# Two-layer conditioned decoder: convolution, spatial gating, sparse paged attention, feed-forward

A Trainium2 kernel in Tile, and a series of changes to it. Each change is traced through the code, then its result is given.

The kernel keeps activations as tiles of 128 partitions and takes its large SBUF tiles from `Slots`, a first-in first-out list of 46 ids, each of which is a tag of pool `sb` with one buffer; nine of the ids form `ring` for streamed weights. Weights and activations are split into a float32r high part and a remainder, and TensorE accumulates the products in PSUM. During startup and `even`, the class `Units` loads sixteen cache units and compresses each in two halves. `prompt_attention` runs 32 units of four heads, interleaves the scores of one unit with the values of the unit before, and fits the steps of `sample_attention` between them. All semaphores are generated from the tracked accesses to tiles; `get` and `put` in the code decide which tiles follow each other in a slot.

## The inputs

The reference program's inputs, by name, type and shape:

~~~text
x_prompt: float32 [1, 1024, 1024]
x_sample: float32 [8, 1, 1024]
state_conv: float32 [1, 8, 30, 512]
cache_cmp_k: float32 [1, 80, 128, 4, 64]
cache_cmp_v: float32 [1, 80, 128, 4, 64]
cache_sel_k: float32 [1, 80, 128, 4, 64]
cache_sel_v: float32 [1, 80, 128, 4, 64]
state_win_k: float32 [1, 8, 512, 4, 64]
state_win_v: float32 [1, 8, 512, 4, 64]
page_table: int32 [8, 8]
c_prompt: float32 [1, 1024]
c_sample: float32 [8, 1024]
ada_w: float32 [2, 1024, 6144]
ada_b: float32 [2, 6144]
norm_mix_g: float32 [2, 1024]
norm_ffn_g: float32 [2, 1024]
ffn_w1: float32 [2, 1024, 4096]
ffn_w2: float32 [2, 4096, 1024]
even_w_in: float32 [1, 1024, 2048]
even_w_out: float32 [1, 1024, 1024]
conv_w: float32 [1, 31, 512]
conv_b: float32 [1, 512]
conv_ln_g: float32 [1, 512]
conv_ln_b: float32 [1, 512]
sgu_ln_g: float32 [1, 512]
sgu_ln_b: float32 [1, 512]
sgu_w: float32 [1, 4, 128, 128]
sgu_b: float32 [1, 4, 128]
odd_w_in: float32 [1, 1024, 2608]
odd_w_out: float32 [1, 1024, 1024]
cmp_pe_k: float32 [1, 32, 64]
cmp_w1_k: float32 [1, 32, 64, 128]
cmp_w2_k: float32 [1, 128, 64]
cmp_pe_v: float32 [1, 32, 64]
cmp_w1_v: float32 [1, 32, 64, 128]
cmp_w2_v: float32 [1, 128, 64]
final_norm_g: float32 [1024]
~~~

## The kernel

This version passes the check below. Parts that the changes do not touch are left out, as marked.

~~~python
from collections import deque
from contextlib import ExitStack
from itertools import count
import concourse.bass as bass
import concourse.tile as tile
from concourse import mybir
FT = mybir.dt.float32
FR = mybir.dt.float32r
I32 = mybir.dt.int32
AF = mybir.ActivationFunctionType
OP = mybir.AluOpType
AX = mybir.AxisListType
P = 128
D = 1024
KT = 8
S = 1024
B = 8
T = S + B
CH = 344
NSLOT = 46
NRING = 9
SW = 1056
EPS = 1e-6
STEPS, QT3 = 3, 3
SKIP = ()
ORD = [(0, 7, 1, 6, 2, 5, 3, 4)] * 3 + [(0, 7, 1, 6, 2, 5, 4, 3)]
CHUNKS = [(0, 344, 344), (344, 688, 344), (688, 1024, 336)]
START = "lplppprrxlpyarprllApprarprslrAapsprplarAsrprlprApprmlmprmpr"
class Slots:
    def __init__(self, pool, ids):
        self.pool = pool
        self.free = deque(ids)
        self.at = {}
    def get(self, name, dt=FT, shape=None):
        i = self.free.popleft()
        t = self.pool.tile([P, SW] if shape is None else shape, dt, name=name, tag=f"s{i}",
                           padded_shape=None)
        self.at[id(t)] = (i, t)
        return t
    def put(self, *tiles):
        for t in tiles:
            if isinstance(t, (list, tuple)):
                self.put(*t)
            else:
                self.free.append(self.at.pop(id(t))[0])
def body(tc, I, O, ctx):
    nc = tc.nc
    pe, act, dve, pool, sp = nc.tensor, nc.scalar, nc.vector, nc.gpsimd, nc.sync
    cst = ctx.enter_context(tc.tile_pool(name="cst", bufs=1))
    sb = ctx.enter_context(tc.tile_pool(name="sb", bufs=1))
    adp = tc.alloc_tile_pool(name="adp", bufs=1, reuse_waits="tile")
    ps_pool = [tc.alloc_tile_pool(name="psa", bufs=1, space=bass.MemoryType.PSUM)]
    sl = Slots(sb, range(NSLOT - NRING))
    ring = Slots(sb, range(NSLOT - NRING, NSLOT))
    def mmps(name="mm"):
        return ps_pool[0].tile([P, 512], FT, name=name, tag="mm", bufs=6)
    def auxps(name="aux"):
        return ps_pool[0].tile([P, 512], FT, name=name, tag="aux", bufs=2)
    def load_small(name, shape, pl=cst):
        t = pl.tile(shape, FT, name="c_" + name)
        act.dma_start(t, I[name])
        return t
    cT = load_small("cT", [P, KT, 32], adp)
    ptab = cst.tile([1, 64], I32, name="ptab")
    sp.dma_start(ptab, I["page_table"])
    sel = load_small("sel", [P, 18], adp)
    eps_t = cst.tile([P, 1], FT, name="eps_t")
    dve.memset(eps_t, EPS)
    ones_d = cst.tile([P, P], FT, name="ones_d")
    dve.memset(ones_d, 1.0 / D)
    ones_h = cst.tile([P, P], FT, name="ones_h")
    dve.memset(ones_h, 1.0 / 512)
    xs = cst.tile([P, KT, B], FT, name="xs")
    ys = cst.tile([P, KT, B], FT, name="ys")
# ... lines 75 to 85 left out
    ada = [cst.tile([P, 48, 9], FT, name=f"ada{l}") for l in range(2)]
    scl = [[cst.tile([P, KT, 9], FT, name=f"scl{l}{i}") for i in range(2)] for l in range(2)]
    def ada_raw(l, j, k, pl):
        raw = pl.get("adaw")
        sp.dma_start(raw[:, :1024], I["ada_w"][l, j, k])
        return raw
    def ada_mm(p, k, ws):
        for a in range(2):
            for i in range(2):
                g = 2 * a + i
                pe.matmul(p[32 * g:32 * g + 32, :], sT[:, k + i, :], ws[i][:, a * 512:(a + 1) * 512],
                          start=k == 0, stop=k == KT - 2)
    def ada_end(l, j, p):
        s = adp.tile([P, 512], FT, name="adas", tag="adas")
        act.activation(s, p, AF.Copy)
        q = auxps("padat")
        for i in range(4):
            pe.matmul(q[:, i * 18:i * 18 + 18], s[:, i * 128:i * 128 + 128], sel, start=True, stop=True)
        js = slice(j * 8, j * 8 + 8)
        dve.tensor_add(ada[l][:, js, :].rearrange("p (a i) b -> p i a b", i=4),
                       q[:, :72].rearrange("p (i a b) -> p i a b", i=4, a=2),
                       ada_b[:, l, js].rearrange("p (a i) -> p i a", i=4)[:, :, :, None].to_broadcast([P, 4, 2, 9]))
        if j in (1, 4):
            ada_scale(l, j // 3)
    half_p = [None]
    def ada_load(l, j, h, pl):
        return l, j, h, [ada_raw(l, j, k, pl) for k in range(4 * h, 4 * h + 4)], pl
    def ada_half(a):
        l, j, h, ws, pl = a
        if h == 0:
            half_p[0] = mmps("pada")
        for n in (0, 2):
            ada_mm(half_p[0], 4 * h + n, ws[n:n + 2])
        pl.put(ws)
        if h == 1:
            ada_end(l, j, half_p[0])
    def ada_steps(vectors, pl):
        todo = [(l, j, k) for l, j in vectors for k in range(0, KT, 2)]
        def fetch(l, j, k):
            return [ada_raw(l, j, k + i, pl) for i in range(2)]
        ws = fetch(*todo[0])
        for n, (l, j, k) in enumerate(todo):
            if k == 0:
                p = auxps("pada")
            ada_mm(p, k, ws)
            pl.put(ws)
            if n < len(todo) - 1:
                ws = fetch(*todo[n + 1])
            else:
                ring.free.extend(pl.free)
            if k == KT - 2:
                ada_end(l, j, p)
            yield
    def ada_scale(l, i):
        g = (gmix, gffn)[i]
        dve.scalar_tensor_tensor(scl[l][i], ada[l][:, 24 * i + 8:24 * i + 16, :], 1.0,
                                 g[:, l, :, None].to_broadcast([P, KT, 9]), op0=OP.add, op1=OP.mult)
    def split(raw, hi, lo, eng=None):
        act.activation(hi, raw, AF.Copy)
        (eng or dve).tensor_sub(lo, raw, hi)
    def granule(src, width=1024, eng=None, name="w"):
        raw = ring.get(name + "r")
        sp.dma_start(raw[:, :width], src)
        hi, lo = ring.get(name + "h", FR), ring.get(name + "l", FR)
        split(raw[:, :width], hi[:, :width], lo[:, :width], eng or pool)
        ring.put(raw)
        return hi, lo
    class Norm:
        def __init__(self, l, i, pl=None):
            self.l, self.i, self.pl = l, i, pl or sl
            self.acc, self.sq, self.rs, self.t = (self.pl.get(n) for n in ("nacc", "nsq", "nrs", "nt"))
            self.n = self.m = 0
        def piece(self, tile, n, w):
            return tile[:, (n % 3) * CH:(n % 3) * CH + w]
        def chunk(self, c):
            self.stat(c)
            self.apply(c)
        def stat(self, c):
            c0, c1, w = CHUNKS[c]
            a = self.acc[:, c0:c0 + CH]
            act.activation(a[:, :w], x[0][:, c0:c1], AF.Square)
            for k in range(1, KT):
                s = self.piece(self.sq, self.n, w)
                self.n += 1
                act.activation(s, x[k][:, c0:c1], AF.Square)
                dve.tensor_add(a[:, :w], a[:, :w], s)
            if c == 2:
                s = self.piece(self.sq, self.n, 64)
                self.n += 1
                xf = xs.rearrange("p k b -> p (k b)")
                dve.tensor_mul(s, xf, xf)
                dve.reduce_sum(a[:, w:w + B], s.rearrange("p (k b) -> p b k", k=KT), axis=AX.X)
            q = auxps("pn")
            pe.matmul(q[:, :CH], ones_d, a, start=True, stop=True)
            r = self.rs[:, c0:c0 + CH]
            act.activation(r, q[:, :CH], AF.Sqrt, bias=eps_t)
            dve.reciprocal(r, r)
        def apply(self, c):
            c0 = CHUNKS[c][0]
            r = self.rs[:, c0:c0 + CH]
            if self.l is None:
                self.out(c, r)
            else:
                self.mod(c, r)
            if c == 2:
                self.pl.put(self.acc, self.sq, self.rs, self.t)
        def mod(self, c, r):
            c0, c1, w = CHUNKS[c]
            sc, sh = scl[self.l][self.i], ada[self.l][:, 24 * self.i:24 * self.i + 8, :]
            if c == 2:
                ts = self.acc[:, :64].rearrange("p (k b) -> p k b", k=KT)
                dve.tensor_mul(ts, xs, r[:, None, w:w + B].to_broadcast([P, KT, B]))
                dve.tensor_mul(ts, ts, sc[:, :, 1:9])
                dve.tensor_add(ts, ts, sh[:, :, 1:9])
            for k in range(KT):
                if c == 2:
                    act.activation(hh[k][:, S:T], ts[:, k, :], AF.Copy)
                    dve.tensor_sub(hl[k][:, S:T], ts[:, k, :], hh[k][:, S:T])
                t = self.piece(self.t, self.m, w)
                self.m += 1
                dve.scalar_tensor_tensor(t, x[k][:, c0:c1], sc[:, k, 0:1], r[:, :w], op0=OP.mult, op1=OP.mult)
                act.activation(hh[k][:, c0:c1], t, AF.Identity, bias=sh[:, k, 0:1])
                if k in (2, 5):
                    pool.tensor_scalar(t, t, sh[:, k, 0:1], None, op0=OP.add)
                    pool.tensor_sub(hl[k][:, c0:c1], t, hh[k][:, c0:c1])
                else:
                    dve.scalar_tensor_tensor(hl[k][:, c0:c1], t, sh[:, k, 0:1], hh[k][:, c0:c1], op0=OP.add,
                                             op1=OP.subtract)
# ... lines 214 to 251 left out
    def resid_s(l, gi):
        dve.tensor_mul(ys, ys, ada[l][:, gi:gi + 8, 1:9])
        dve.tensor_add(xs, xs, ys)
    def out_proj(l, wname, ks, norm):
        for c in range(3):
            for mt in range(8):
                wh, wl = granule(I[wname][mt])
                pt = {c: mmps()}
                dense(pt, wh, wl, hh, hl, ks, 0, (c,))
                ring.put(wh, wl)
                resid(l, 16, mt, pt[c], c, True)
            if c == 2:
                resid_s(l, 16)
            norm.chunk(c)
    def ffn(l, nxt, fill):
        fr = sl.get("ffr")
        cnt = [0]
        NS = 8
# ... lines 270 to 288 left out
        def f2(s):
# ... lines 290 to 301 left out
            else:
                sl.put(fr)
                norm = Norm(*nxt)
                for c in range(3):
# ... lines 306 to 313 left out
                    if c == 2:
                        resid_s(l, 40)
                    norm.chunk(c)
            sl.put(us)
        pts = lead([I["ffn_w1"][l, mt] for mt in range(2)], ("f0", "f1"))
# ... lines 319 to 327 left out
    def even(half):
# ... lines 329 to 334 left out
        C = [sl.get(f"C{i}") for i in range(4)]
        sgs = cst.tile([P, B], FT, name="sgs")
        todo = deque()
        def conv_ops(i, A):
            o = C[i][:, :S]
            def tap(j):
                if j == 0:
                    dve.tensor_scalar(o, A[:, 0:S], conv_w[:, i, 0:1], cvec[:, 0, i:i + 1], op0=OP.mult, op1=OP.add)
                else:
                    dve.scalar_tensor_tensor(o, A[:, j:j + S], conv_w[:, i, j:j + 1], o, op0=OP.mult, op1=OP.add)
            for j in range(31):
                todo.append(lambda j=j: tap(j))
        def pump(n):
            for _ in range(min(n, len(todo))):
                todo.popleft()()
        As = [sl.get("A") for _ in range(3)]
        for i in range(4):
            pump(len(todo) - 62)
            A = As[i % 3]
            dve.memset(A[:, :30], 0.0)
            gh, gl = granule(I["even_in"][4 + i])
            pg = [mmps("pg") for _ in range(3)]
            dense(pg, gh, gl, hh, hl, range(KT), 0, (0, 1, 2))
            ring.put(gh, gl)
            for c, (c0, c1, w) in enumerate(CHUNKS):
                act.activation(A[:, 30 + c0:30 + c1], pg[c][:, :w], AF.Sigmoid)
                if c == 2:
                    act.activation(sgs, pg[c][:, w:w + B], AF.Sigmoid)
            pump(8)
            half()
            half()
            ah, al = granule(I["even_in"][i])
            pa = [mmps("pa") for _ in range(3)]
            dense(pa, ah, al, hh, hl, range(KT), 0, (0, 1, 2))
            ring.put(ah, al)
            for c, (c0, c1, w) in enumerate(CHUNKS):
                dve.tensor_mul(A[:, 30 + c0:30 + c1], A[:, 30 + c0:30 + c1], pa[c][:, :w])
                if c == 2:
                    dve.tensor_mul(win[:, i, :, 30], pa[c][:, w:w + B], sgs)
            pool.dma_start(O[2][i], A[:, S:S + 30])
            conv_ops(i, A)
            pump(4)
            half()
            half()
            pump(8)
        while half():
            pass
        pool.dma_start(O[3], win[:, :, :, 1:31])
        todo.append(lambda: sl.put(As))
        t = sl.get("wt")
        for i in range(4):
            tv = t[:, (i % 4) * 248:(i % 4) * 248 + 248].rearrange("p (b j) -> p b j", b=B)
            dve.tensor_mul(tv, win[:, i], conv_w[:, i, None, :].to_broadcast([P, B, 31]))
            dve.reduce_sum(C[i][:, S:T], tv, axis=AX.X)
            dve.tensor_scalar(C[i][:, S:T], C[i][:, S:T], cvec[:, 0, i:i + 1], None, op0=OP.add)
        sl.put(wins, t)
        lngs, ws = sl.get("lng"), sl.get("ws")
        lng = lngs[:, :1024].rearrange("p (a d) -> p a d", a=2)
        act.dma_start(lng, I["sgu_ln"][None].to_broadcast([P, 2, 512]))
        wsT = ws[:, :512].rearrange("p (a d) -> p a d", a=4)
        act.dma_start(wsT, I["sgu_wT"])
        w00 = cst.tile([P, 4], FT, name="w00")
        act.dma_start(w00, I["sgu_wT"][0:1, :, 0].to_broadcast([P, 4]))
        for g in range(4):
            pool.affine_select(wsT[:, g, :], wsT[:, g, :], pattern=[[1, P]], compare_op=OP.is_ge, fill=0.0, base=0,
                               channel_multiplier=-1)
        bs = ws[:, 512:1024].rearrange("p (a d) -> p a d", a=4)
        act.dma_start(bs, I["sgu_b"][None].to_broadcast([P, 4, P]))
        vecs = deque((j, h) for j in range(2, 5) for h in range(2))
        U = [sl.get(f"U{i}") for i in range(4)]
        for i in range(4):
            wh, wl = granule(I["even_in"][8 + i])
            aw = ada_load(0, *vecs.popleft(), sl)
            pu = [mmps("pu") for _ in range(3)]
            dense(pu, wh, wl, hh, hl, range(KT), 0, (0, 1, 2))
            ring.put(wh, wl)
            for c in range(3):
                act.activation(U[i][:, c * CH:(c + 1) * CH], pu[c][:, :CH], AF.Gelu_apprx_tanh)
            pump(5)
            ada_half(aw)
        sm, sq, rs = sl.get("lsm"), sl.get("lsq"), sl.get("lrs")
        def conv_norm(c):
# ... lines 417 to 435 left out
        def conv_silu(c):
            cc = slice(c * CH, (c + 1) * CH)
            for i in range(4):
                act.activation(C[i][:, cc], C[i][:, cc], AF.Silu, bias=cvec[:, 2, i:i + 1], scale=cvec[:, 1, i:i + 1])
            for i in range(4):
                split(C[i][:, cc], hh[i][:, cc], hl[i][:, cc])
        V = []
        st = cst.tile([P, 9, 6], FT, name="vst")
        mv = cst.tile([P, 9, 2], FT, name="vmv")
        vr = cst.tile([P, 9], FT, name="vr")
# ... lines 446 to 467 left out
        def vat(t):
            return V[t // 2][:, (t % 2) * 512:(t % 2) * 512 + 512]
# ... lines 470 to 479 left out
        def u_split(c):
            cc = slice(c * CH, (c + 1) * CH)
            for g in range(4):
                split(U[g][:, cc], hh[4 + g][:, cc], hl[4 + g][:, cc])
        for t0 in (0, 3, 6):
# ... lines 485 to 507 left out
            if t0 == 6:
# ... lines 509 to 511 left out
                gs = cst.tile([P, 4, B], FT, name="gs")
# ... lines 513 to 519 left out
    def cmp_weights(kv, eng=None):
        first = kv not in cmp_bias
        if first:
            pt = cst.tile([P, 16], FT, name=f"pe{kv}")
            act.dma_start(pt, I["cmp_pe"][kv])
            cmp_bias[kv] = cst.tile([P, 1], FT, name=f"peb{kv}")
# ... lines 526 to 555 left out
    def compress(w, bias, ch, g):
        q = mmps("pc")
        for jh in range(2):
            compress_half(q, w, ch[jh], jh)
        act.activation(g, q[:, :256], AF.Gelu_apprx_tanh, bias=bias)
# ... lines 561 to 563 left out
    def gather(dst, src, i, q=None):
        q = q or sp
        mine = gathers.setdefault(id(q), [])
        with ExitStack() as st:
            if len(mine) >= 8:
                st.enter_context(tc.issue_after(mine[-8].ins))
            v = q.value_load(ptab[0:1, i:i + 1], min_val=0, max_val=79)
        mine.append(q.dma_start(dst, src[bass.ds(v, 1)].rearrange("o p x -> (o p) x")))
    class Units:
        def __init__(self):
            self.left = deque((kv, b) for kv in range(2) for b in range(B))
            self.raw, self.ch, self.now = deque(), deque(), None
            self.ws, self.res = [None, None], [None, None]
        def load(self, queues=None):
            if self.left:
                kv, b = self.left.popleft()
                queues = queues or (sp,)
                raw = [sl.get("graw") for _ in range(2)]
                for pg in range(8):
                    gather(raw[pg // 4][:, (pg % 4) * 256:(pg % 4) * 256 + 256],
                           I["cache_cmp"][:, :, kv * 256:(kv + 1) * 256], b * 8 + pg, queues[pg % len(queues)])
                self.raw.append([kv, b, raw, 0])
        def prep(self, eng=None):
            if not self.raw:
                return
            u = self.raw[0]
            kv, b, raw, jh = u
            if b == 0 and jh == 0:
                if self.ch:
                    return
                self.ws[kv], self.res[kv] = cmp_weights(kv, eng), sl.get("cres")
            hi, lo = sl.get("ch", FR), sl.get("cl", FR)
            for t in (hi, lo):
                (eng or dve).memset(t[:, 1024:1026].bitcast(FT), 0.0)
            for h in range(2):
                src = raw[h][:, :1024].rearrange("p (g j x c) -> p j x g c", g=4, j=2, c=8)[:, jh]
                dh = hi[:, :1024].rearrange("p (x g c) -> p x g c", g=8, c=8)[:, :, h * 4:h * 4 + 4, :]
                dl = lo[:, :1024].rearrange("p (x g c) -> p x g c", g=8, c=8)[:, :, h * 4:h * 4 + 4, :]
                split(src, dh, dl, eng)
            self.ch.append((kv, b, jh, hi, lo))
            u[3] = 1
            if jh == 1:
                sl.put(raw)
                self.raw.popleft()
        def run(self):
            if not self.ch:
                return False
            kv, b, jh, hi, lo = self.ch.popleft()
            w, bias = self.ws[kv]
            if jh == 0:
                self.q = mmps("pc")
            compress_half(self.q, w, (hi, lo), jh)
            sl.put(hi, lo)
            if jh == 1:
                unit_end(kv, b, self.q, w, bias, self.res[kv])
            return True
    def unit_end(kv, b, q, w, bias, res):
        g = cst.tile([P, 256], FT, name="cg", tag="cg")
# ... lines 622 to 644 left out
    gates = cst.tile([P, 9, 48], FT, name="gates")
# ... lines 646 to 678 left out
    def project(R):
# ... lines 680 to 682 left out
        R["ks"] = cst.tile([P, 2, 2, B], FT, name="ks")
        R["cks"] = cst.tile([P, 4, B], FT, name="cks")
        R["qs"] = cst.tile([P, 2, 2, 4, B], FT, name="qs")
        def tile3(mt, name):
            wh, wl = granule(I["odd_in"][mt])
            pt = [mmps(name) for _ in range(3)]
            dense(pt, wh, wl, hh, hl, range(KT), 0, (0, 1, 2))
            ring.put(wh, wl)
            return pt
# ... lines 692 to 798 left out
    def topk_bias(out, score, nb, m8, mr):
        dve.max(m8, score)
        dve.match_replace(mr, m8, score, -2.0)
        dve.tensor_scalar(out, mr, -2.0, -1e30, op0=OP.not_equal, op1=OP.mult)
    od = tc.dram_tile([KT, P, S], FT, name="od")
    def prompt_attention(R, psb):
# ... lines 805 to 807 left out
        act.dma_start(cc[:, :832], I["ccx"])
        cmpb = cc[:, :512].rearrange("p (t n) -> p t n", t=8)
        mask0 = cc[:, 512:576]
        nf = cc[:, 576:704].rearrange("p (t a n) -> p t a n", t=4, a=2)
        kcx, vcx = R["kcx"], R["vcx"]
        cnt = [0]
        sample = deque(sample_attention(R, lambda: psb.tile([P, 512], FT, name="sa", tag="sa")))
        def spsum():
            return psb.tile([P, 2, 512], FT, name="S", tag="S", bufs=2)
        nop = [0]
        def obank():
            nop[0] += 1
            second = nop[0] % 2 == 0 and R.get("osT") is not None
            return psb.tile([P, 512], FT, name="op", tag="sa" if second else "O")
        def load_k(kv):
            K = {}
            for w in (1, 0):
                for m in range(2):
                    t = sl.get("K", FR)
                    sp.dma_start(t[:, :S].bitcast(FT),
                                 kd[w, m, kv].rearrange("a r t -> (a r) t")[None].to_broadcast([2, 64, S]))
                    K[w, m] = t
            return K
        def load_q(n):
            (kv, qt), i = order[n], n % 2
            if i == 0:
                qpc[:] = [sl.get("q", FR), sl.get("pc")]
            q, pc = qpc[0][:, i * 512:i * 512 + 512], qpc[1][:, i * 512:i * 512 + 512]
            ts = slice(qt * P, (qt + 1) * P)
            sp.dma_start(pc[:, 256:].rearrange("p (g t) -> p g t", g=2),
                         qp[kv, :, :, :, :, ts].rearrange("a h r g t -> (a h r) g t"))
            sp.dma_start(q.rearrange("p (g t) -> p g t", g=4).bitcast(FT),
                         qd[kv, :, :, :, :, ts].rearrange("m h r g t -> (m h r) g t"))
            return q, pc, list(qpc)
        class Unit:
            def __init__(self, n, K, q, om):
                (self.kv, self.qt), self.pos = order[n], n % 8
                kv, qt, self.K, self.om = self.kv, self.qt, K, om
                q, self.pcs, self.held = q
                self.qr = [q[:, g * P:(g + 1) * P] for g in range(4)]
                self.gt = gates[:, qt, kv * 12:kv * 12 + 12].rearrange("p (g b) -> p g b", b=3)
                self.t0 = max(0, qt - 4)
                self.nw = qt - self.t0 + 1
                self.slots = [[], []]
                self.p = [[], []]
                self.bsl = None
            def compressed(self):
                kv, qt, gt = self.kv, self.qt, self.gt
                qu = self.pcs[:, 256:]
                sm = small.tile([P, 120], FT, name="sm", tag="sm", bufs=3)
                scv = spsum()[:, :, :P].rearrange("p a (g n) -> p a g n", g=2)
                for g in (0, 2, 1, 3):
                    rows = slice(g // 2 * 64, g // 2 * 64 + 64)
                    pe.matmul(scv[:, g // 2, g % 2, :], qu[rows, g % 2 * P:g % 2 * P + P], kcx[rows, kv * 64:(kv + 1) * 64],
                              start=True, stop=True)
                pc = self.pc = self.pcs[:, :256].rearrange("p (g n) -> p g n", g=4)
                dve.tensor_add(pc.rearrange("p (a g) n -> p a g n", a=2), scv,
                               cmpb[:, qt, None, None, :].to_broadcast([P, 2, 2, 64]))
                mx, sme, rg = sm[:, 0:4], sm[:, 4:8], sm[:, 8:12]
                dve.reduce_max(mx, pc, axis=AX.X)
                dve.tensor_scalar(mx, mx, -0.125, None, op0=OP.mult)
                for g in range(4):
                    act.activation(pc[:, g], pc[:, g], AF.Exp, bias=mx[:, g:g + 1], scale=0.125,
                                   accum_out=sme[:, g:g + 1])
                if qt == 0:
                    dve.tensor_mul(pc, pc, mask0[:, None, :].to_broadcast([P, 4, 64]))
                    dve.reduce_sum(sme, pc, axis=AX.X)
                dve.tensor_scalar(sme, sme, 1e-30, None, op0=OP.max)
                dve.reciprocal(rg, sme)
                dve.tensor_mul(pc, pc, rg[:, :, None].to_broadcast([P, 4, 64]))
                self.bias = ca[:, (7 - qt) * P:1024]
                if qt >= 4:
                    nb = 2 * qt + 2
                    pps = sm[:, 52:118]
                    dve.memset(pps[:, 0:1], 0.0)
                    dve.reduce_sum(pps[:, 1:65], pc.rearrange("p g n -> p n g"), axis=AX.X)
                    imp, m8, mr = sm[:, 12:28], sm[:, 28:36], sm[:, 36:52]
                    dve.reduce_sum(imp, pps[:, 1:65].rearrange("p (j i) -> p j i", i=4), axis=AX.X)
                    dve.tensor_add(imp, imp, pps[:, 0:64].rearrange("p (j i) -> p j i", i=4)[:, :, 0])
                    dve.tensor_mul(imp, imp, nf[:, qt - 4, 0])
                    dve.tensor_add(imp, imp, nf[:, qt - 4, 1])
                    topk_bias(mr, imp, 16, m8, mr)
                    self.bsl = sl.get("bias")
                    nk = (qt + 1) * P
                    pool.tensor_tensor(self.bsl[:, :nk].rearrange("p (j i) -> p j i", i=64),
                                      mr[:, :nb, None].to_broadcast([P, nb, 64]),
                                      self.bias.rearrange("p (j i) -> p j i", i=64), op=OP.add)
                    self.bias = self.bsl[:, :nk]
                pool.tensor_mul(pc, pc, gt[:, :, 0:1].to_broadcast([P, 4, 64]))
            def score(self, w, g):
                if w:
                    nk, k0, bias = self.nw * P, self.t0 * P, cb[:, (5 - self.nw) * P:640]
                else:
                    nk, k0, bias = (self.qt + 1) * P, 0, self.bias
                two = nk > 512
                hw = nk // 2 if two else nk
                if g == 0:
                    sm2 = small.tile([P, 16], FT, name="sm2", tag="sm2", bufs=4)
                    self.sm2 = [sm2[:, 4 * i:4 * i + 4] for i in range(4)]
                mx, nm, sme, rg = self.sm2
                if two or g % 2 == 0:
                    self.st = spsum()
                    self.slots[w].append(sl.get("p"))
                st, a0 = self.st, 0 if two else g % 2
                for m in range(2):
# ... lines 913 to 924 left out
                act.activation(p, p, AF.Exp, bias=nm[:, g:g + 1], scale=0.125, accum_out=sme[:, g:g + 1])
                self.p[w].append(p)
                if g == 3:
                    dve.tensor_scalar(sme, sme, 1e-30, None, op0=OP.max)
# ... lines 929 to 938 left out
            def scores(self):
                return [lambda w=w, g=g: self.score(w, g) for w in (1, 0) for g in range(4)]
            def values(self):
                steps = ([("c", 0, 0)] + [("w", j, self.t0 + j) for j in range(self.nw)]
                         + [("s", j, j) for j in range(self.qt + 1)])
                return [lambda n=n, s=s: self.value(n, len(steps), *s) for n, s in enumerate(steps)]
            def value(self, n, total, kind, j, kt):
# ... lines 946 to 949 left out
                tp = psb.tile([P, 4, P], FT, name="tp", tag="tp", bufs=2)
# ... lines 951 to 968 left out
                if n % 2 == 1 or n == total - 1:
                    sl.put(self.ptt)
                if kind == "w" and j == self.nw - 1:
                    sl.put(self.slots[1])
                if n == total - 1:
                    sl.put(self.slots[0])
                    qs = slice(self.qt * P, (self.qt + 1) * P)
                    for h2 in range(2):
                        act.activation(self.om[h2][:, qs], self.op[:, h2 * P:(h2 + 1) * P], AF.Copy)
                    if self.pos % 2 == 1:
                        sl.put(self.held[1])
                    if self.pos == 7 and kv < 3:
                        for h2 in range(2):
                            pool.dma_start(od[kv * 2 + h2], self.om[h2][:, :S])
                        sl.put(self.om)
        order = [(kv, qt) for kv in range(4) for qt in ORD[kv]]
        back = {}
        def turned(i):
            if i > 1:
                k = i - 2
                t = back.pop(k)
                hh[k], hl[k] = sl.get(f"hh{k}", FR), sl.get(f"hl{k}", FR)
                split(t[:, :S], hh[k][:, :S], hl[k][:, :S], pool if i % 2 else dve)
                sl.put(t)
            if i < 7:
                t = back[i - 1] = sl.get(f"om{i - 1}")
                sp.dma_start(t[:, :S], od[i - 1])
        K = load_k(0)
# ... lines 997 to 999 left out
        for n in range(33):
            u = None
            if n < 32:
                if n % 8 == 0:
                    om = [sl.get("om") for _ in range(2)]
                    if n:
                        K = Kn
                u = Unit(n, K, q, om)
                if n < 31:
                    q = load_q(n + 1)
                u.compressed()
            new, old = u.scores() if u else [], last.values() if last else []
            len_old = len(old)
            while new or old:
                if new and (not old or len(new) * len_old >= len(old) * 8):
                    new.pop(0)()
                else:
                    old.pop(0)()
            for _ in range(STEPS if u and u.pos == QT3 else 1):
                if sample and not (u and u.pos in SKIP and sample[0][0]):
                    sample.popleft()[1]()
            if u and u.pos == 7:
                sl.put(list(K.values()))
            if u and u.pos == 7 and u.kv < 3:
                Kn = load_k(u.kv + 1)
            if u and u.kv == 3 and 1 <= u.pos <= 7:
                turned(u.pos)
            last = u
        while sample:
            sample.popleft()[1]()
        R["om"] = om
        sl.put(ca, cb, cc, R["kcxs"])
    def sample_attention(R, bank):
        sc = sl.get("swork")
        act.dma_start(sc[:, :246], I["sconst"])
        bm, rm, om = sc[:, 0:4], sc[:, 4:12], sc[:, 12:20]
        grp, scb = sc[:, 20:148], sc[:, 148:212]
        nfs = sc[:, 212:246].rearrange("p (a n) -> p a n", a=2)
        gd = tc.dram_tile([B, 48], FT, name="gd")
        pool.dma_start(gd, gates[:B, 8, :])
        wk_ = sc[:, 256:]
        gt = wk_[:, 0:3]
        pool.dma_start(gt, gd.rearrange("b (h c) -> (b h) c", c=3))
        mx, sm, rg, nm = wk_[:, 4:8], wk_[:, 8:11], wk_[:, 12:15], wk_[:, 16:19]
        sn, m8, mr, imp, bl = wk_[:, 20:22], wk_[:, 24:32], wk_[:, 32:49], wk_[:, 52:69], wk_[:, 72:89]
        pc, pps, tw = wk_[:, 128:192], wk_[:, 192:261], wk_[:, 272:288]
        pz = wk_[:, 304:320]
        dve.memset(pps, 0.0)
# ... lines 1048 to 1052 left out
        for v in range(2):
            for a in range(2):
                for par in range(2):
                    o = qv[:, v, a].rearrange("p (x y) c -> p x y c", y=2)[:, :, par, par * 16:par * 16 + 16]
                    dve.tensor_mul(o.rearrange("p x (k g) -> p x k g", k=4),
                                   R["qs"][:, v, a].rearrange("p g (x y) -> p x y g", y=2)[:, :, par, None, :]
                                   .to_broadcast([P, 4, 4, 4]),
                                   bm[:, None, :, None].to_broadcast([P, 4, 4, 4]))
        def qk(q, v, n, b2, rhs):
            for half in range(2):
                for bp in range(4):
                    b = 2 * bp + b2
                    pe.matmul(q[32 * bp:32 * bp + 32, :n], qv[:, v, half, b], rhs(b, half),
                              start=half == 0 and b2 == 0, stop=half == 1 and b2 == 1)
        def softmax(s, i):
            dve.tensor_scalar(nm[:, i:i + 1], mx[:, 0:1], -0.125, None, op0=OP.mult)
            act.activation(s, s, AF.Exp, bias=nm[:, i:i + 1], scale=0.125, accum_out=sm[:, i:i + 1])
            dve.tensor_scalar(sm[:, i:i + 1], sm[:, i:i + 1], 1e-30, None, op0=OP.max)
            dve.reciprocal(rg[:, i:i + 1], sm[:, i:i + 1])
        held = {}
        def fetch_sk(kh, b2):
            kt = held["sk", kh, b2] = [sl.get("skr") for _ in range(4)]
            for bp in range(4):
                for pg in range(4):
                    gather(kt[bp][:, pg * 256:(pg + 1) * 256], I["cache_sk"], (2 * bp + b2) * 8 + kh * 4 + pg)
        def fetch_wk(b2):
            kt = held["wk", b2] = [sl.get("wkr") for _ in range(4)]
            for bp in range(4):
                b = 2 * bp + b2
                v = kt[bp][:, :1026].rearrange("p (a n) -> p a n", a=2)
                sp.dma_start(v[:, :, :512], I["win_k"][b])
                dve.tensor_copy(v[:, :, 512], R["ks"][:, :, 1, b])
                pool.dma_start(O[16][b], v[:, :, 1:513])
        def fetch_sv(pp):
            vr = held["sv", pp] = [sl.get("svr") for _ in range(4)]
            for i in range(2):
                for bp in range(4):
                    for b2 in range(2):
                        gather(vr[bp][:, (i * 2 + b2) * 256:(i * 2 + b2) * 256 + 256], I["cache_sv"],
                               (2 * bp + b2) * 8 + pp * 2 + i)
# ... lines 1093 to 1105 left out
        def fetch_vc():
            vc = held["vc"] = [sl.get("vcs") for _ in range(2)]
            for i in range(2):
                for a in range(2):
                    sp.dma_start(vc[i][:64, :1024].rearrange("c (m a x) -> c m a x", a=2, x=256)[:, :, a],
                                 vcd[a * 64:a * 64 + 64, i * 512:i * 512 + 512].rearrange("c (m x) -> c m x", m=2))
# ... lines 1112 to 1179 left out
        def turn():
# ... lines 1181 to 1188 left out
            q = bank()
            pe.transpose(q[:64, 0:P], pc, ident)
            pe.transpose(q[:B, P:2 * P], pz[:, 0:8], ident)
            pe.transpose(q[:B, 2 * P:3 * P], pz[:, 8:16], ident)
# ... lines 1193 to 1207 left out
        def values(kind, pp):
            acc, pts, vr = held["acc"], held["pts"], held.pop((kind, pp))
            for i in range(2):
                t = pp * 2 + i
                src = pts[2] if kind == "wv" else pts[t // 4]
                for bp in range(4):
                    pe.matmul(acc[32 * bp:32 * bp + 32, :], src[:, (t % 4) * P + 32 * bp:(t % 4) * P + 32 * bp + 32],
                              vr[bp][:, i * 512:(i + 1) * 512], start=False, stop=kind == "wv" and t == 3)
            sl.put(vr)
        def pick():
            acc, ex = held["acc"], sl.get("sex")
            held["ex"] = ex
            dve.tensor_mul(ex[:, :512].rearrange("p (e d) -> p e d", e=8), acc.rearrange("p (e d) -> p e d", e=8),
                           om[:, :, None].to_broadcast([P, 8, 64]))
            dve.reduce_sum(ex[:, 512:576], ex[:, :512].rearrange("p (e d) -> p d e", e=8), axis=AX.X)
            dve.tensor_copy(ex[:, 576:640], ex[:, 512:576])
        def end():
            q = bank()
            ex = held["ex"]
            pe.transpose(q[:, :P], ex[:, 512:640], ident)
            R["osT"] = cst.tile([P, P], FT, name="osT")
            act.activation(R["osT"], q[:, :P], AF.Copy)
            sl.put(ex, held["pts"], sc)
        return [(f.__name__.startswith("fetch"), lambda f=f, a=a: f(*a)) for f, *a in [
            (compressed,), (fetch_sk, 0, 0), (blocks,), (fetch_sk, 0, 1), (selected, 0, 0), (fetch_sk, 1, 0),
            (selected, 0, 1), (fetch_sk, 1, 1), (selected, 1, 0), (fetch_wk, 0), (selected, 1, 1), (fetch_wk, 1),
            (window, 0), (fetch_vc,), (window, 1), (fetch_sv, 0), (turn,), (first_values,), (fetch_sv, 1),
            (values, "sv", 0), (fetch_sv, 2), (values, "sv", 1), (fetch_sv, 3), (values, "sv", 2), (fetch_wv, 0),
            (values, "sv", 3), (fetch_wv, 1), (values, "wv", 0), (values, "wv", 1), (pick,), (end,)]]
    units = Units()
    hh, hl = [], []
    def load_x(ks, src):
        for k in ks:
            x[k] = sl.get(f"x{k}")
            sp.dma_start(x[k][:, :S], src[k])
    def half(eng=pool, queues=(sp,), ahead=1):
        units.prep(eng)
        if len(units.raw) < ahead:
            units.load(queues)
        return units.run()
    both = (sp, pool)
    norm = Norm(0, 0, ring)
    aw, n_ada, n_stat, n_mod = deque(), count(), count(), count()
    def ada_fetch():
        j = next(n_ada)
        aw.append(ada_load(0, j // 2, j % 2, sl))
    def mod():
        if not hh:
            hh.extend(sl.get(f"hh{k}", FR) for k in range(KT))
            hl.extend(sl.get(f"hl{k}", FR) for k in range(KT))
        norm.apply(next(n_mod))
    steps = {"l": lambda: units.load(both), "p": units.prep, "P": lambda: units.prep(pool), "r": units.run,
             "x": lambda: load_x(range(4), I["xT"]), "y": lambda: load_x(range(4, 8), I["xT"]),
             "a": ada_fetch, "A": lambda: ada_half(aw.popleft()), "s": lambda: norm.stat(next(n_stat)), "m": mod}
    for c in START:
        steps[c]()
    sl.put(x)
    even(half)
    for k in range(KT):
        x[k] = sl.get(f"x{k}")
        sp.dma_start(x[k][:, :S], I["xT"][k])
    out_proj(0, "even_out", range(KT), Norm(0, 1))
    adr = Slots(sb, [ring.free.popleft() for _ in range(2)])
    ffn(0, (1, 0), ada_steps([(0, 5)] + [(1, j) for j in range(6)], adr))
    R = {}
    xd = tc.dram_tile([KT, P, S], FT, name="xd")
    for k in range(KT):
        sp.dma_start(xd[k], x[k][:, :S])
    sl.put(x)
    adp.release()
    small = ctx.enter_context(tc.tile_pool(name="small", bufs=1))
    project(R)
    sl.put(hh, hl)
    hh[:], hl[:] = [None] * KT, [None] * KT
    sl.free.extend(ring.free)
    ring.free.clear()
    ps_pool[0].release()
    psb = tc.alloc_tile_pool(name="psb", bufs=1, space=bass.MemoryType.PSUM, reuse_waits="tile")
    prompt_attention(R, psb)
    psb.release()
    ps_pool[0] = tc.alloc_tile_pool(name="psc", bufs=1, space=bass.MemoryType.PSUM, reuse_waits="tile")
    for t in R["V"]:
        sl.put(t)
    for _ in range(NRING):
        ring.free.append(sl.free.popleft())
    om = R["om"]
    for k in (6, 7):
        hh[k], hl[k] = sl.get(f"hh{k}", FR), sl.get(f"hl{k}", FR)
    smp = cst.tile([P, KT, B], FT, name="smp")
    for a in range(2):
        rows = slice(a * 64, a * 64 + 64)
        dve.tensor_copy(smp[rows].rearrange("p (q r) b -> p q r b", r=2),
                        R["osT"][rows].rearrange("p (b q a r) -> p a q r b", q=4, a=2, r=2)[:, a])
    for c0, c1, _ in CHUNKS:
        for k in (6, 7):
            split(om[k - 6][:, c0:c1], hh[k][:, c0:c1], hl[k][:, c0:c1])
    for k in range(KT):
        split(smp[:, k, :], hh[k][:, S:T], hl[k][:, S:T])
    for k in range(KT):
        x[k] = sl.get(f"x{k}")
# ... lines 1308 to 1312 left out
_OUTS = [
# ... lines 1314 to 1317 left out
def _layout(i):
    import numpy as np
    f = {k: np.asarray(v) for k, v in i.items()}
    r = {}
    c = np.ascontiguousarray
    def tiles(w, mt_w=128):
        k, m = w.shape
        return c(w.reshape(k // 128, 128, m // mt_w, mt_w).transpose(2, 1, 0, 3).reshape(m // mt_w, 128, -1))
    r["xT"] = c(f["x_prompt"][0].T.reshape(8, 128, 1024))
    r["xsT"] = c(f["x_sample"][:, 0].T.reshape(8, 128, 8).transpose(1, 0, 2))
    cc = np.concatenate([f["c_prompt"], f["c_sample"], np.zeros((23, 1024), np.float32)], 0)
# ... lines 1329 to 1380 left out
    sconst = [one(row[:, None] // 32 == np.arange(4)), one(rb[:, None] == np.arange(8)),
              one((rb[:, None] % 2 == np.arange(8) // 4) & (rk[:, None] == np.arange(8) % 4)),
              one(row[:, None] // 4 == row[None, :] // 4),
              np.where(np.tile(np.arange(64), (128, 1)) < 63, 0.0, -1e30).astype(np.float32),
              np.tile(np.where(fs, 0.0, 1.0), (128, 1)), np.tile(np.where(fs, 1e4, 0.0), (128, 1))]
# ... lines 1386 to 1391 left out
    r["cos"] = np.tile(np.cos(ang), (4, 1)).astype(np.float32)
    r["sin"] = np.tile(np.sin(ang), (4, 1)).astype(np.float32)
# ... lines 1394 to 1411 left out
def kernel(**inputs):
# ... lines 1413 to 1419 left out
    for name, a in _layout(inputs).items():
        arrays[f"in_{name}_dram"] = a
        I[name] = nc.dram_tensor(f"in_{name}_dram", a.shape, _mybir.dt.from_np(a.dtype), kind="ExternalInput").ap()
    O = [nc.dram_tensor(f"out_{i}_dram", s, FT, kind="ExternalOutput").ap() for i, s in enumerate(_OUTS)]
# ... lines 1424 to 1440 left out
~~~

## The check

Each version is built for the chip and then run in the instruction-level simulator with its race detector on. The run must end, and the outputs must be finite and agree with the reference within bounds. A version can fail by a data race (a PSUM bank conflict among them), a semaphore race, a deadlock, NaN or inf, wrong values, a read of memory that it has not written, or a refusal by the build. The simulator fills memory that was never written with NaN and refuses most reads of bytes that still belong to an earlier tile. Tile gives a tile its slot at its first write; tiles of one tag take their slots in the order in which the code first writes them, while other ready work may be reordered; a deadlock over slots is found when the kernel is built.

## Change 1, to the kernel above

This one passes the check and is taken as given; a later change starts from it.

~~~diff
--- before.py
+++ after.py
@@ -1,6 +1,5 @@
 from collections import deque
 from contextlib import ExitStack
-from itertools import count
 import concourse.bass as bass
 import concourse.tile as tile
 from concourse import mybir
@@ -25,7 +24,6 @@
 SKIP = ()
 ORD = [(0, 7, 1, 6, 2, 5, 3, 4)] * 3 + [(0, 7, 1, 6, 2, 5, 4, 3)]
 CHUNKS = [(0, 344, 344), (344, 688, 344), (688, 1024, 336)]
-START = "lplppprrxlpyarprllApprarprslrAapsprplarAsrprlprApprmlmprmpr"
 class Slots:
     def __init__(self, pool, ids):
         self.pool = pool
@@ -377,8 +375,6 @@
             half()
             half()
             pump(8)
-        while half():
-            pass
         pool.dma_start(O[3], win[:, :, :, 1:31])
         todo.append(lambda: sl.put(As))
         t = sl.get("wt")
@@ -1020,7 +1016,7 @@
                     sample.popleft()[1]()
             if u and u.pos == 7:
                 sl.put(list(K.values()))
-            if u and u.pos == 7 and u.kv < 3:
+            if u and u.pos == 6 and u.kv < 3:
                 Kn = load_k(u.kv + 1)
             if u and u.kv == 3 and 1 <= u.pos <= 7:
                 turned(u.pos)
@@ -1247,20 +1243,33 @@
         return units.run()
     both = (sp, pool)
     norm = Norm(0, 0, ring)
-    aw, n_ada, n_stat, n_mod = deque(), count(), count(), count()
-    def ada_fetch():
-        j = next(n_ada)
-        aw.append(ada_load(0, j // 2, j % 2, sl))
-    def mod():
-        if not hh:
-            hh.extend(sl.get(f"hh{k}", FR) for k in range(KT))
-            hl.extend(sl.get(f"hl{k}", FR) for k in range(KT))
-        norm.apply(next(n_mod))
-    steps = {"l": lambda: units.load(both), "p": units.prep, "P": lambda: units.prep(pool), "r": units.run,
-             "x": lambda: load_x(range(4), I["xT"]), "y": lambda: load_x(range(4, 8), I["xT"]),
-             "a": ada_fetch, "A": lambda: ada_half(aw.popleft()), "s": lambda: norm.stat(next(n_stat)), "m": mod}
-    for c in START:
-        steps[c]()
+    units.load(both)
+    units.prep()
+    units.prep()
+    units.load(both)
+    load_x(range(4), I["xT"])
+    half(None, both)
+    units.load(both)
+    half(None, both)
+    load_x(range(4, 8), I["xT"])
+    aw = ada_load(0, 0, 0, sl)
+    for _ in range(2):
+        half(None, both)
+        half(None, both, 2)
+    for j in range(4):
+        ada_half(aw)
+        if j < 3:
+            aw = ada_load(0, (j + 1) // 2, (j + 1) % 2, sl)
+            half(None, both)
+            norm.stat(j)
+            half(None, both, 2 if j < 2 else 1)
+    hh += [sl.get(f"hh{k}", FR) for k in range(KT)]
+    hl += [sl.get(f"hl{k}", FR) for k in range(KT)]
+    for c in range(3):
+        norm.apply(c)
+        if c == 0:
+            for _ in range(4):
+                half()
     sl.put(x)
     even(half)
     for k in range(KT):
~~~

## Change 2, on top of change 1

~~~diff
--- before.py
+++ after.py
@@ -1,5 +1,6 @@
 from collections import deque
 from contextlib import ExitStack
+from itertools import count
 import concourse.bass as bass
 import concourse.tile as tile
 from concourse import mybir
@@ -24,6 +25,7 @@
 SKIP = ()
 ORD = [(0, 7, 1, 6, 2, 5, 3, 4)] * 3 + [(0, 7, 1, 6, 2, 5, 4, 3)]
 CHUNKS = [(0, 344, 344), (344, 688, 344), (688, 1024, 336)]
+START = "lplppprrxlpyarprllApprarprslrAapsprplarAsrprlprApprmlmprmpr"
 class Slots:
     def __init__(self, pool, ids):
         self.pool = pool
@@ -375,6 +377,8 @@
             half()
             half()
             pump(8)
+        while half():
+            pass
         pool.dma_start(O[3], win[:, :, :, 1:31])
         todo.append(lambda: sl.put(As))
         t = sl.get("wt")
@@ -1016,7 +1020,7 @@
                     sample.popleft()[1]()
             if u and u.pos == 7:
                 sl.put(list(K.values()))
-            if u and u.pos == 6 and u.kv < 3:
+            if u and u.pos == 7 and u.kv < 3:
                 Kn = load_k(u.kv + 1)
             if u and u.kv == 3 and 1 <= u.pos <= 7:
                 turned(u.pos)
~~~

The change restores the `count` import, the `START` string and the `while half()` loop, moves `load_k` back to `pos` 7, and keeps the written-out startup calls. Two things are to be checked: whether the slots that `load_k` takes after `sl.put(list(K.values()))` can be released without waiting on the new `K` tiles, and whether `while half()` ends with every unit run.

`load_k` takes four slots. At `pos` 7 the line `sl.put(list(K.values()))` has just appended four ids, so the live count returns to what it was; the version it starts from held eight `K` tiles through that trip, so four fewer are asked for. The two `adr` ids come back once, so each id belongs to one live tile or one free entry. An id reaches `load_k` after a `put` that follows its old tile's uses in the code. Each new `K` tile therefore waits only on earlier code, and nothing earlier waits on it.

The written-out startup makes 2 `units.prep()` calls and 2 + 4 + 6 + 4 = 16 `half` calls. Of the 18 preps the last two return, since unit (1, 0) meets 2 and then 1 entries in `self.ch`. The 16 runs finish the 16 halves of `kv` 0.

The 16 calls in `even` prepare and run one half each, which makes 32. The `while half()` call finds `raw`, `left` and `ch` empty, `run` returns `False`, and the loop ends. No line reads `START` or `count`.

Verdict: it passes the check.

Result: the version passed the check.

## Change 3, to the kernel above

~~~diff
--- before.py
+++ after.py
@@ -377,8 +377,6 @@
             half()
             half()
             pump(8)
-        while half():
-            pass
         pool.dma_start(O[3], win[:, :, :, 1:31])
         todo.append(lambda: sl.put(As))
         t = sl.get("wt")
@@ -855,14 +853,13 @@
                 kv, qt, gt = self.kv, self.qt, self.gt
                 qu = self.pcs[:, 256:]
                 sm = small.tile([P, 120], FT, name="sm", tag="sm", bufs=3)
-                scv = spsum()[:, :, :P].rearrange("p a (g n) -> p a g n", g=2)
+                scv = spsum()[:, 0, :256].rearrange("p (g n) -> p g n", g=4)
                 for g in (0, 2, 1, 3):
                     rows = slice(g // 2 * 64, g // 2 * 64 + 64)
-                    pe.matmul(scv[:, g // 2, g % 2, :], qu[rows, g % 2 * P:g % 2 * P + P], kcx[rows, kv * 64:(kv + 1) * 64],
+                    pe.matmul(scv[:, g, :], qu[rows, g % 2 * P:g % 2 * P + P], kcx[rows, kv * 64:(kv + 1) * 64],
                               start=True, stop=True)
                 pc = self.pc = self.pcs[:, :256].rearrange("p (g n) -> p g n", g=4)
-                dve.tensor_add(pc.rearrange("p (a g) n -> p a g n", a=2), scv,
-                               cmpb[:, qt, None, None, :].to_broadcast([P, 2, 2, 64]))
+                dve.tensor_add(pc, scv, cmpb[:, qt, None, :].to_broadcast([P, 4, 64]))
                 mx, sme, rg = sm[:, 0:4], sm[:, 4:8], sm[:, 8:12]
                 dve.reduce_max(mx, pc, axis=AX.X)
                 dve.tensor_scalar(mx, mx, -0.125, None, op0=OP.mult)
~~~

The change drops the `while half()` loop from `even` and puts the four score blocks of `compressed` into one bank of the `S` tile instead of two. Two things are to be checked: whether matmuls on the two `rows` halves of the array can write that bank without overlapping in time, and whether all units have run before `even` moves on without the loop.

`spsum()` is `[P, 2, 512]` float32, so each middle index is 2 KiB, one bank. The kernel above sends the lower `rows` to bank 0 and the upper to bank 1 through `g // 2`. The new `spsum()[:, 0, :256]` puts all four blocks of 64 columns into bank 0.

The order `(0, 2, 1, 3)` places `g` 0, contracting partitions 0 to 63, directly before `g` 2, contracting 64 to 127. Both write all 128 partitions of bank 0, in columns 0 to 63 and 128 to 191. The columns are disjoint, both run on TensorE, and no line between them waits. The Trainium skill's page "TensorE: Matmul & The Clock Gate" has matmuls of different row tiles overlap, starting about 4 ns apart, so issue order does not separate them. Its page "PSUM — Partial Sum Buffer" leaves ordering row tiles on one bank to software, and gives error 1004 from 4 columns up. These write 64, so the `S` tile is raced, on a chip too.

For the loop, the 16 `r` steps and 16 `half` calls already cover the 32 halves.

Verdict: it fails with a data race.

Result: the version failed with a data race.

~~~text
PsumBankConflict: PSUM bank conflict (core 0): PE WRITE(S_14823) and the earlier PE WRITE(S_14823) both use PSUM bank 0, partitions 0-31, and nothing orders them: the earlier instruction is PE instruction #9109 and engine PE is only synchronized with PE instructions through #9045. PSUM collision: two Tensor Engine matmuls from different row tiles (stationary operands at SBUF partitions 0 and 64, tiling mode 64x128) write the same PSUM bank quadrant (partitions 0-127 and 0-127) without ordering. The PE array runs different row tiles of one tiling mode concurrently; on trn2 this is NRT error 1004 (PSUM_COLLISION) at 4 or more fp32 columns per matmul and silently wrong sums at 1-2 columns. Order the two with a semaphore wait, or put them on different banks. (neuron-cc's scheduler fences such pairs, in a pass concourse does not run; Tile serializes the accesses to each PSUM bank.)
[cut]
~~~

## Change 4, to the kernel above

~~~diff
--- before.py
+++ after.py
@@ -377,8 +377,6 @@
             half()
             half()
             pump(8)
-        while half():
-            pass
         pool.dma_start(O[3], win[:, :, :, 1:31])
         todo.append(lambda: sl.put(As))
         t = sl.get("wt")
~~~

The change removes the `while half(): pass` loop that follows the four projection rounds in `even`. Two things are to be checked: whether the `r` steps of `START` and the sixteen `half` calls in `even` together run both halves of all sixteen units, and whether `units.prep` at the change of `kv`, where it returns while `self.ch` holds entries, leaves no half behind.

`START` holds 9 `l`, 18 `p` and 16 `r`. Each unit needs two preps. Eight loads bring in the `kv` 0 units and the first 16 preps split them; the ninth load brings unit (1, 0). The last two `p` meet `b == 0 and jh == 0` with 2 and then 1 entries in `self.ch`, so they return. Each `r` finds an entry, and the sixteenth empties `self.ch`: 16 halves are run, and unit (1, 0) waits in `raw` with `jh` 0.

The four rounds of `even` call `half` four times each. The first call finds `self.ch` empty, so the change of `kv` goes through and `self.ws[1]` is set. Of each pair of calls, the first prepares and runs half 0; the second prepares half 1, pops `raw`, loads the next unit if one is left and runs. Sixteen calls finish units (1, 0) to (1, 7), 32 halves in all.

At the removed loop, `prep` would return at `if not self.raw`, `load` would find `self.left` empty, and `run` would return `False`. No half is left behind, and no instruction is lost.

Verdict: it passes the check.

Result: the version passed the check.
